# A change to a kernel

A Trainium2 kernel in raw Bass. Each change is traced through the code before it is run; then its result is given, and at the end why.

## The inputs

From the reference program:

~~~python
D_MODEL = 2048
BATCH = 1
SEQ = 256
DEPTH = 1
D_MIX = D_MODEL
D_POOL = D_MIX // 2
POOL_WINDOWS = (2, 4, 8, 16)
N_POOL_GROUPS = len(POOL_WINDOWS)
POOL_GROUP = D_POOL // N_POOL_GROUPS
D_ATTN = D_MIX - D_POOL
HEAD_DIM = 128
N_HEADS = D_ATTN // HEAD_DIM
IDX_HEADS = 16
IDX_DIM = 64
TOPK_MAX = 256
Q_BLOCK = 128
D_FF = 5632
CONV_WIDTH = 3
EPS = 1e-6
D_IN = D_POOL + 3 * D_ATTN + IDX_HEADS * IDX_DIM + IDX_DIM + IDX_HEADS
DEPTH_2 = 2
N_MIXERS = 2
N_FOX_LAYERS = (DEPTH_2 + 1) // 2
N_RET_LAYERS = DEPTH_2 // 2
FOX_HEAD_DIM = 128
FOX_HEADS = D_MODEL // FOX_HEAD_DIM
FOX_WIDTH = FOX_HEADS * FOX_HEAD_DIM
FOX_BLOCK = 128
FOX_IN_COLS = 4 * FOX_WIDTH + FOX_HEADS
RET_QK_DIM = 256
RET_HEADS = D_MODEL // RET_QK_DIM
RET_V_DIM = 2 * RET_QK_DIM
RET_QK_WIDTH = RET_HEADS * RET_QK_DIM
RET_V_WIDTH = RET_HEADS * RET_V_DIM
RET_CHUNK = 128
RET_IN_COLS = 2 * RET_QK_WIDTH + 2 * RET_V_WIDTH
ROPE_BASE = 10000.0
LN_EPS = 1e-5
GN_EPS = 1e-6
QK_EPS = 1e-6
def setup_inputs(seed=0):
    out = dict(first_inputs(seed))
    for name, value in second_inputs(seed + 1).items():
        if name != "x":
            out[name + "_2"] = value
    return out
def setup_inputs(seed=0):
    import zlib
    import numpy as np
    out = dict(_drawn_inputs(seed))
    spreads = {}
    factors = {'pool_scale': 4.675,
     'q_norm_g': 8.0,
     'k_norm_g': 8.0,
     'ffn_norm_g': 4.061,
     'conv_b': 8.0,
     'fox_b_f_2': 3.858,
     'fox_q_gain_2': 8.0,
     'fox_k_gain_2': 8.0}
    for name, (base, spread) in spreads.items():
        noise = np.random.default_rng([zlib.crc32(name.encode()), seed]).standard_normal(out[name].shape)
        drawn = base * np.exp(spread * noise) if base else spread * noise
        out[name] = jnp.asarray(drawn.astype(out[name].dtype))
    for name, factor in factors.items():
        out[name] = (out[name] * factor).astype(out[name].dtype)
    return out
~~~

## The kernel

This version passes the check below. Parts that the changes do not touch are left out, as marked.

~~~python
import numpy as np
import concourse.bass as bass
from concourse import mybir
from contextlib import ExitStack
F32 = mybir.dt.float32
F32R = mybir.dt.float32r
ALU = mybir.AluOpType
ACT = mybir.ActivationFunctionType
AX = mybir.AxisListType.X
P = 128
S = 256
TOK = S // P
# ... lines 13 to 52 left out
TAIL = 3 * TAIL_STRIDE + 6
HALF_AT = 8
RET_STRIDE, RET_TAIL_STRIDE = 10, 8
V_LO_AT = 25
TURN_AT, RET_TURN_AT = 26, 29
# ... lines 58 to 64 stand in the diff
OUT_PARTS = ((0, 0, D // 2), (0, D // 2, D // 2), (1, 0, D // 2), (1, D // 2, COL), (1, 3 * COL, COL))
L1_CHUNKS = 16 + 2 + 16 + 24 + 16 + 24 + 8 + 8
L1_BLOCKS = 2 + 1 + 2 + 3 + 8 + 3 + 4 + 8
FFN_IN, FFN_OUT = 2 * CH, NOUT * 2
FOX_IN, FOX_OUT = 4 * CH, NOUT * 2
# ... lines 70 to 86 left out
    def at(self, k=0, times=1):
        v = (self.base + k) * times
        return v if self.i is None else self.i * (self.per * times) + v
# ... lines 90 to 95 left out
def constants():
# ... lines 97 to 111 left out
    return {
# ... lines 113 to 116 left out
        "decay": np.ascontiguousarray(dec.reshape(P, -1), dtype=np.float32),
    }
def mixers_kernel(nc, x, x_cols, w_in_narrow, fox_w_forget, w_in, pool_w, w_out, w_up, w_down, fox_w_in, fox_b_f, fox_w_out,
# ... lines 120 to 122 left out
    with ctx:
        def sb(name, shape, dt=F32):
            return ctx.enter_context(nc.sbuf_tensor(name, shape, dt))
        def sem(name):
            return ctx.enter_context(nc.semaphore(name))
# ... lines 128 to 138 left out
        qk_at = nc.sbuf_base
# ... lines 140 to 143 left out
        s_sb = sb("s_sb", [P, 3 * P])
# ... lines 145 to 147 left out
        p_sb = heads[:, S:S + 3 * P]
        pT = heads[:, S + 3 * P:S + 6 * P]
# ... lines 150 to 188 left out
        arena_at = nc.sbuf_base
# ... lines 190 to 202 left out
        c_dram = nc.dram_tensor("forget_sums", [FOX_HEADS, S], F32)
        rp = arena[:, 4096:6144]
        up_turned = z[:, 2:4, :, :].rearrange("p a t (f b c) -> p a t f b c", f=4, b=P // QUAD)
        qkT = qk[:].rearrange("p t h c -> p (t h c)").rearrange("p (g s) -> p g s", g=8)
        def squares_of(buffer):
# ... lines 208 to 213 stand in the diff
        def square(squares, k, g0, n):
            b, a = k % 4, k // 4
            out = qkT[QUAD * b:QUAD * (b + 1), g0:g0 + n, :].rearrange("p g (t a c) -> p t a g c", t=TOK, a=4)[:, :, a]
            return out, squares[QUAD * a:QUAD * (a + 1), :, g0:g0 + n, b, :]
        def rounded(name, at, *shape):
            return nc.alloc_sbuf_tensor_at(name, [P, *shape], F32R, offset=at)
        v_hi = rounded("v_hi", z_at + 2 * TOK * COL * 4, RET_PAIR, TOK, COL)
# ... lines 221 to 226 stand in the diff
        M = [mix_banks[:, b, :] for b in range(4)]
        G_FFN, G_POOL, G_Q, G_K, G_FQ, G_FK, G_LG, G_LB = 0, 16, 24, 25, 26, 27, 28, 44
        G_FOX4 = 60
        VECTORS = 68
        raw_full = [sem(f"raw_full{k}") for k in range(RAW)]
# ... lines 232 to 260 left out
        want, got, added, pc = sem("power_want"), sem("power_got"), sem("power_added"), sem("power_const")
        W_RET = 4 + FOX_GROUPS + 1
        class Att:
            def __init__(self, p):
                self.gated = sem(p + "gated")
                self.tanh = sem(p + "tanh")
# ... lines 267 to 273 stand in the diff
                self.s_mm, self.maxed, self.exped = sem(p + "s_mm"), sem(p + "maxed"), sem(p + "exped")
                self.p_mm, self.p_sb = sem(p + "p_mm"), sem(p + "p_sb")
                self.normal, self.y_sb = sem(p + "normal"), sem(p + "y_sb")
                self.y_mm, self.y_hi, self.y_lo = sem(p + "y_mm"), sem(p + "y_hi"), sem(p + "y_lo")
        att, fox = Att("att_"), Att("fox_")
        r_rot, r_gated, r_tanh = sem("r_rot"), sem("r_gated"), sem("r_tanh")
# ... lines 280 to 283 left out
        r_v_lo, r_s_parts = sem("r_v_lo"), sem("r_s_parts")
        r_t, r_y, r_y_mm, r_hi, r_lo = (sem("r_" + n) for n in ("t", "y", "y_mm", "hi", "lo"))
# ... lines 286 to 312 left out
        def _(sp):
# ... lines 314 to 332 left out
            def x_rows(k):
                c = slice(k * COL, (k + 1) * COL)
# ... lines 335 to 412 left out
        def _(pool):
            def load(dst, src, s):
                pool.dma_start(dst, src).then_inc(s, 16)
            def power(k, o, i_, eps, folded=0):
# ... lines 417 to 419 left out
                nc.gpsimd.tensor_tensor(o, i_, pconst[:, c:c + 1].to_broadcast([P, n]), ALU.add).then_inc(added, 1)
# ... lines 421 to 462 left out
            pool.wait_ge(fox.biased, FOX_HEADS)
# ... lines 464 to 483 left out
        def _(pe):
            def mm(o, l, r, start, stop):
                return nc.tensor.matmul(o, l, r, start=start, stop=stop)
# ... lines 487 to 500 left out
            def high_first(g, b, c):
                pe.wait_ge(lo_done, g.at(1))
                slot = g.base % SPLIT
                def high(k):
                    for t in range(TOK):
                        xh = x_hi[:, KC * c + k, t * P:(t + 1) * P]
                        mm(acc[b][t][:], xh, w_hi[:, slot, k * COL:(k + 1) * COL], c == 0 and k == 0, False)
                        mm(acc[b][t][:], xh, w_lo[:, slot, k * COL:(k + 1) * COL], False, False)
                def low(k):
                    for t in range(TOK):
                        done = mm(acc[b][t][:], x_lo[:, KC * c + k, t * P:(t + 1) * P],
# ... lines 512 to 554 left out
            def xt(phase, j):
# ... lines 556 to 563 left out
                for k in range(2):
                    for t in range(TOK):
                        apart = phase == 3 and j == 0
                        c = t * P if apart else k * S + t * P
                        done = nc.tensor.transpose(M[3 * k if apart else j % 4][:, c:c + P],
                                                   res[:, t, (2 * j + k) * P:(2 * j + k + 1) * P], ident[:])
                    if apart and k == 0:
                        done.then_inc(ln_first_t, 1)
                done.then_inc(xt_mm, 1)
            def warm(n, lhs, rhs):
                for _ in range(n):
                    mm(M[2][:, 0:P], lhs, rhs, True, True)
            def last_rows(g, blk, y0):
# ... lines 577 to 579 left out
                for t in range(TOK):
                    for k in range(KC):
                        wh, wl = w_hi[:, slot, k * COL:(k + 1) * COL], w_lo[:, slot, k * COL:(k + 1) * COL]
                        yh, yl = y_hi[:, y0 + k, t * P:(t + 1) * P], y_lo[:, y0 + k, t * P:(t + 1) * P]
                        mm(acc[par][t][:], yh, wh, k == 0, False)
                        mm(acc[par][t][:], yh, wl, False, False)
                        done = mm(acc[par][t][:], yl, wh, False, k == KC - 1)
# ... lines 587 to 596 left out
            def narrow_block(g, blk, n, kk):
# ... lines 598 to 600 left out
                for c in range(KT // kk):
                    pe.wait_ge(lo_done, g.at(c + 1))
                    slot = (g.base + c) % SPLIT
                    for k in range(kk):
                        wh, wl = w_hi[:, slot, k * n:k * n + P], w_lo[:, slot, k * n:k * n + P]
                        t = c * kk + k
                        mm(o, wh, x_hi[:, t, :], t == 0, False)
                        mm(o, wl, x_hi[:, t, :], False, False)
                        done = mm(o, wh, x_lo[:, t, :], False, t == KT - 1)
                    done.then_inc(used, 1)
            def forget_block(g, blk):
# ... lines 612 to 616 left out
                for k in range(KT):
                    w = w_hi[:, g.base % SPLIT, k * FORGET_PAD:k * FORGET_PAD + n]
                    mm(o, w, x_hi[:, k, :], k == 0, False)
                    done = mm(o, w, x_lo[:, k, :], False, k == KT - 1)
                done.then_inc(used, 1)
            none = lambda s: None
            def att_step(A, what, n, h, group, blk0):
                if what == "T":
                    if A is fox:
# ... lines 626 to 634 left out
                elif what == "S":
                    if A is fox:
# ... lines 637 to 640 left out
                    q, k = (qkT[:, h, :], qkT[:, GROUP + h, :]) if A is fox else (qT[:, 0, :], kT[:, 0, :])
                    if h > 0:
                        pe.wait_ge(A.maxed, n.at())
                    for t in range(TOK):
                        o = M[1][:, t * P:(1 + 2 * t) * P]
                        done = mm(o, q[:, t * P:(t + 1) * P], k[:, 0:(t + 1) * P], True, True)
                    done.then_inc(A.s_mm, 1)
                elif what == "PT":
                    pe.wait_ge(A.normal, n.at(1))
                    if h > 0:
                        pe.wait_ge(A.p_sb, n.at())
# ... lines 652 to 668 stand in the diff
                        if s - late - stride * h in at:
                            att_step(A, at[s - late - stride * h], n.plus(h), h, group, blk0)
                return step
            def att_tail(g, blk, y0, step, y0_last, lo, phase):
                for s in range(TAIL):
# ... lines 674 to 682 left out
            def columns_block(g, free, banks, step, slot=0, phase=None, halved=False, first=FIRST_HALF):
                def part(c, order):
                    at = (g.base + c) % SPLIT
                    for n, (k, half) in enumerate(order):
# ... lines 687 to 693 left out
                        for f in (2 * half, 2 * half + 1):
                            cols_of = slice(k * COL + f * P, k * COL + (f + 1) * P)
                            o = banks[:, f, :].rearrange("p (a s) -> p a s", a=2)
                            if kt > 0:
                                mm(o[:, 0, :], w_lo[:, at, cols_of], x_hi[:, kt, :], False, False)
                            done = mm(o, w_hi[:, at, cols_of], x_both[:, :, kt, :], kt == 0, kt == KT - 1)
                            if kt == 0:
                                mm(o[:, 0, :], w_lo[:, at, cols_of], x_hi[:, kt, :], False, False)
                    return done
                def long_first(c):
                    at = (g.base + c) % SPLIT
                    def high(k):
                        kt = c * KC + k
                        for f in range(NOUT):
                            w = w_hi[:, at, k * COL + f * P:k * COL + (f + 1) * P]
                            mm(banks[:, f, :].rearrange("p (a s) -> p a s", a=2), w, x_both[:, :, kt, :], kt == 0, False)
                    def low(k):
                        for f in range(NOUT):
                            w = w_lo[:, at, k * COL + f * P:k * COL + (f + 1) * P]
                            done = mm(banks[:, f, 0:S], w, x_hi[:, c * KC + k, :], False, False)
# ... lines 714 to 755 left out
            def spread(s):
                if s == 13:
                    pe.wait_ge(v_full, 16)
                    pe.wait_ge(d_full, 1)
                    mm(acc[1][0][:, 0:S], ones[:], diag, True, True).then_inc(rbc_mm, 1)
# ... lines 761 to 763 left out
            def indexer(s):
# ... lines 765 to 779 left out
                for t in range(TOK):
                    for h in pair:
                        half = slice(IDX_DIM * (h % 2), IDX_DIM * (h % 2 + 1))
                        done = mm(M[h % 2][:, t * P:(1 + 2 * t) * P], qiT[half, h // 2, t * P:(t + 1) * P],
# ... lines 784 to 788 left out
            def pool_step(s):
                t = s - POOL_AT
                if 0 <= t < 8:
# ... lines 792 to 797 left out
                    for k in range(2):
                        done = mm(M[t % 2][:, 0:S], pw[:, 2 * (t // 2) + k, (t % 2) * P:(t % 2 + 1) * P],
# ... lines 800 to 813 left out
            def scales(s):
                if s == 4:
                    pe.wait_ge(d_full, 2)
                    mm(M[3][:, 0:S], ones[:], diag, True, True).then_inc(rbc_mm, 1)
# ... lines 818 to 856 left out
            def fox_group(i):
# ... lines 858 to 860 left out
                step = att_slots(fox, n, Count(i - 1), blk, STRIDE, SQUARES_AT, HEAD_LATE)
                for b in range(3):
                    in_block(g.plus(8 * b), blk.plus(b), step, 8 * b)
                if i < FOX_GROUPS - 1:
                    in_block(g.plus(24), blk.plus(3), step, 24)
                    pe.wait_ge(fox.y_lo, n.at(4))
# ... lines 867 to 869 left out
                pe.wait_ge(fox.y_lo, n.at(4))
                step = att_slots(fox, Count(FOX_HEADS - 4), Count(FOX_GROUPS - 1), blk.plus(5), TAIL_STRIDE)
                att_tail(g.plus(32), blk.plus(5), 0, step, 4, (fox.y_lo, FOX_HEADS), 3)
            for i in range(1, FOX_GROUPS):
                fox_group(i)
            def ret_step(what, n, h, group, blk0, tail):
                if what == "S":
                    if h == 0:
                        all_out(pe, blk0)
# ... lines 879 to 890 stand in the diff
                    pe.wait_ge(r_v_lo, n.at(1))
                    if h > 0:
                        pe.wait_ge(r_t, n.at())
                    for c, bank, t in ((0, 0, 0), (1, 1, 0), (2, 1, 1)):
                        sh, sl = s_hi[:, c * P:(c + 1) * P], s_lo[:, c * P:(c + 1) * P]
                        vh, vl = v_hi[:, h, t, :], v_lo[:, h, t, :]
                        mm(M[bank][:], sh, vh, c < 2, False)
                        mm(M[bank][:], sh, vl, False, False)
                        done = mm(M[bank][:], sl, vh, False, c != 1)
                    done.then_inc(r_o_mm, 1)
                elif what == "Y":
# ... lines 902 to 949 left out
            def rows_out(t, nb):
# ... lines 951 to 955 left out
                for c in range(2):
# ... lines 957 to 960 left out
                    for k in range(KC):
# ... lines 962 to 964 left out
                        mm(o, xh, wh, kt == 4, False)
                        mm(o, xh, wl, False, False)
                        done = mm(o, xl, wh, False, kt == 7)
# ... lines 968 to 972 left out
        def _(act):
            def a_(o, i_, f, **kw):
                return nc.scalar.activation(o, i_, f, **kw)
            def split(g, k):
# ... lines 977 to 985 left out
                a_(hi, raw[:, g.base % RAW, :], ACT.Copy).then_inc(hi_done, 1)
            def drain(g, blk, zb, free=(), rms=False, to=z):
# ... lines 988 to 991 left out
                for t in range(TOK):
                    done = a_(to[:, zb, t, :], acc[par][t][:], ACT.Copy, **({"scale": rs[:, t:t + 1]} if rms else {}))
                done.then_inc(drained[par], 1)
            def xt_out(phase, j):
# ... lines 996 to 1004 left out
                if phase == 3:
# ... lines 1006 to 1014 left out
                    a_(x_hi[:, 2 * j:2 * j + 2, :].rearrange("p k s -> p (k s)"), tq[:, j % 2, :], ACT.Copy)\
# ... lines 1016 to 1021 left out
                if phase == 2:
                    a_(x_hi[:, 2 * j:2 * j + 2, :].rearrange("p k s -> p (k s)"), M[j % 4][:], ACT.Copy)\
# ... lines 1024 to 1026 left out
                for k in range(2):
                    c = 2 * j + k
                    src = M[j % 4][:, k * S:(k + 1) * S] if phase else xT[:, c, :]
                    done = a_(x_hi[:, c, :], src, ACT.Copy, scale=gain[:, c:c + 1])
                done.then_inc(xt_hi, 1)
            def squares(phase, t):
# ... lines 1033 to 1039 left out
            def first_block(phase, g):
# ... lines 1041 to 1050 left out
                for s in range(CH):
# ... lines 1052 to 1055 left out
                    elif phase == 1 and s < 6:
                        squares(phase, s - 4)
# ... lines 1058 to 1062 left out
            def att_step(A, what, n, h, gq, gk, squares):
                m = Count(h) if A is fox else n
                if what == "E":
                    act.wait_ge(A.qk_mm, n.at(1))
                    if h > 0:
                        act.wait_ge(A.s_mm, n.at())
                    a_(qT[:, 0, :], M[0][:, 0:S], ACT.Copy, scale=gains[:, gq:gq + 1])
                    a_(kT[:, 0, :], M[0][:, S:2 * S], ACT.Copy, scale=gains[:, gk:gk + 1]).then_inc(A.qk_sb, 1)
# ... lines 1071 to 1077 stand in the diff
                        c = slice(t * P, (1 + 2 * t) * P)
                        done = a_(p_sb[:, c], s_sb[:, c], ACT.Exp, bias=nmax[:, t:t + 1], accum_out=sums[:, t:t + 1])
                    done.then_inc(A.exped, 1)
                elif what == "C":
                    act.wait_ge(A.p_mm, m.at(1))
                    if h > 0:
                        act.wait_ge(A.y_mm, n.at())
                    a_(pT, M[2][:, 0:3 * P], ACT.Copy).then_inc(A.p_sb, 1)
# ... lines 1086 to 1098 stand in the diff
                    for h in range(GROUP):
                        m, r = n.plus(h), s - late - STRIDE * h
                        if r == 7:
                            act.wait_ge(fox.y_sb, m.at(1))
                            a_(y_hi[:, y0 + h, :], y_att, ACT.Copy).then_inc(fox.y_hi, 1)
                        elif r == 2:
                            att_step(fox, "P", m, h, G_FQ, G_FK, True)
                        elif r in P_MOVES:
                            p_move(m, h, P_MOVES[r])
                return step
            def att_slots(A, n, gq, gk, y0, gated, stride=STRIDE, late=0):
                def step(s):
                    s = s - late
                    for h in sorted(range(GROUP), key=lambda h: (s - stride * h != 2, h)):
# ... lines 1113 to 1115 left out
                        elif r == (5 if gated else 4):
                            act.wait_ge(*((A.y_sb, m.at(1)) if gated else (A.y_mm, m.at(1))))
                            a_(y_hi[:, y0 + h, :], y_att if gated else M[3][:, 0:S], ACT.Copy).then_inc(A.y_hi, 1)
                return step
            def fox_move(group):
                def step(s):
                    for k in range((s - TURN_AT) * TURN_PER_SLOT, (s + 1 - TURN_AT) * TURN_PER_SLOT):
                        if not 0 <= k < 16:
                            continue
                        if k == 0:
                            act.wait_ge(fox.turned, group.at(1, TOK))
                        out, src = square(fox_turned, k, 0, GROUP)
                        a = k // 4
                        done = a_(out, src, ACT.Copy,
                                  scale=gains[QUAD * a:QUAD * (a + 1), G_FOX4 + k % 4:G_FOX4 + k % 4 + 1])
                        if k == 15:
                            done.then_inc(fox.q_moved, 1)
                return step
            def ret_move(group):
                def step(s):
                    if RET_TURN_AT <= s < RET_TURN_AT + 8:
                        for k in range(2 * (s - RET_TURN_AT), 2 * (s - RET_TURN_AT) + 2):
                            if k == 0:
                                act.wait_ge(r_turned, group.at(1, TOK))
                            done = a_(*square(ret_turned, k, 0, 8), ACT.Copy)
                        if k == 15:
                            done.then_inc(r_qk_act, 1)
                    if s == QK_HI_AT:
                        act.wait_ge(r_qk_act, group.at(0, 2) + 1)
                        for g in range(0, 8, 4):
                            done = a_(qk_hi[:, g:g + 4, :], qkT[:, g:g + 4, :], ACT.Copy)
# ... lines 1147 to 1170 left out
            a_(sums[:], ones[:, 0:TOK], ACT.Copy)
            def by_halves(j):
                for k in range(KC):
                    kt = j * KC + k
                    act.wait_ge(first_x if kt == 0 else x_full[j], 16)
                    a_(x_hi[:, kt, :], xT[:, kt, :], ACT.Copy, scale=att_gain[:, kt:kt + 1])\
                        .then_inc(xt_hi if k else first_hi, 1)
                    act.wait_ge(raw_full[j] if k else (first_raw, second_raw)[j], 16)
                    c = slice(k * COL, (k + 1) * COL)
                    a_(w_hi[:, j, c], raw[:, j, c], ACT.Copy).then_inc(hi_done if k else first_hi, 1)
            def copy_low(out, banks, g, done):
                act.wait_ge(*g)
                a_(out, banks[:, :, S:2 * S], ACT.Copy).then_inc(done, 1)
            def spread(s):
                if s in (8, 9):
                    squares(0, s - 8)
# ... lines 1187 to 1189 left out
                if s == 15:
                    act.wait_ge(rbc_mm, 1)
                    a_(rbc, acc[1][0][:, 0:S], ACT.Copy).then_inc(rbc_sb, 1)
# ... lines 1193 to 1202 left out
            a_(kwT[0:NARROW, :], acc[0][0][0:NARROW, 0:S], ACT.Copy).then_inc(drained[0], 1)
# ... lines 1204 to 1215 left out
            def pool_step(s):
                t = s - POOL_AT
                if 0 <= t < 8:
                    act.wait_ge(py_mm, t + 1)
                    a_(y_hi[:, t, :], M[t % 2][:, 0:S], ACT.Copy, scale=gains[:, G_POOL + t:G_POOL + t + 1])\
# ... lines 1221 to 1237 left out
            drain(Count(98), Count(18), 2, [(att.y_mm, 4)], rms=True)
# ... lines 1239 to 1242 left out
            def copy_out(g, pair):
                act.wait_ge(used, g.at())
                act.wait_ge(u_conv[1], pair.at(0, 2))
                a_(up[1][:, :, 2:S + 2], mix_banks[:, :, S:2 * S], ACT.Copy).then_inc(u_copied, 1)
# ... lines 1247 to 1272 left out
            def high(n, y0, f=0, nf=4):
                act.wait_ge(u_act, n.at(1))
                a_(flat(y_hi[:, y0 + f:y0 + f + nf, :]), flat(conv[1][:, f:f + nf, :]), ACT.Copy).then_inc(u_hi, 1)
# ... lines 1276 to 1322 left out
            def scales(s):
                if s == 6:
                    act.wait_ge(rbc_mm, 2)
                    a_(rbc, M[3][:, 0:S], ACT.Copy).then_inc(rbc_sb, 1)
# ... lines 1327 to 1375 left out
            def gate_move(i, blk):
                def step(s):
                    s = s - GATE_AT
                    if s == 0:
                        block_out(act, blk)
                        if i > 0:
                            act.wait_ge(fox.y_sb, 4 * i)
                    if 0 <= s < 4:
# ... lines 1384 to 1386 left out
                        if s == 3:
                            done.then_inc(fox.gate_moved, 1)
                    elif s == 4:
                        act.wait_ge(fox.gate_moved, i + 1)
# ... lines 1391 to 1394 left out
            def fox_group(i):
# ... lines 1396 to 1401 left out
                drain(g.plus(8), blk, 0, [(fox.turned, i * TOK)])
# ... lines 1403 to 1405 left out
                drain(g.plus(24), blk.plus(2), 2, [(fox.y_mm, i * 4)])
# ... lines 1407 to 1411 left out
                act.wait_ge(fox.y_sb, 4 * i)
# ... lines 1413 to 1436 left out
            def ret_slots(n):
                def one(h, r):
# ... lines 1439 to 1452 left out
                    elif r == Y_PART_AT:
                        act.wait_ge(r_y_moved, m.at(1))
                        a_(y_hi[:, 4 * h:4 * h + 4, :], y_cols, ACT.Copy, scale=0.5).then_inc(r_hi, 1)
# ... lines 1456 to 1510 left out
        def _(v):
# ... lines 1512 to 1537 left out
            def split_part(g, n):
                v.wait_ge(hi_done, g.at(1))
                hi, lo = parts(g)
                c = slice(n * COL, (n + 1) * COL)
# ... lines 1542 to 1544 left out
            def add_out(g, blk, nb, sums_too=False, banks=None):
# ... lines 1546 to 1549 left out
                for t in range(TOK):
                    c = slice(nb * COL, (nb + 1) * COL)
                    if sums_too:
                        done = add_and_sum(t, nb, acc[par][t][:])
                    else:
                        done = V.tensor_tensor(res[:, t, c], acc[par][t] if banks is None else banks[:, 2 * par + t, :],
                                               res[:, t, c], ALU.add)
                done.then_inc(drained[par], 1)
            def add_and_sum(t, nb, o):
                c = slice(nb * COL, (nb + 1) * COL)
                return V.scalar_tensor_tensor(res[:, t, c], o, 1.0, res[:, t, c], ALU.mult, ALU.add,
# ... lines 1561 to 1615 left out
            def ln_moments(k):
                mean, away = mv[:, :, 0:1].rearrange("p t o -> p (t o)"), ln_stat[:, 2, :]
                link(V.tensor_reduce(ln_stat[:, 1, :], ln_sums[:], AX, ALU.add))
                link(V.scalar_tensor_tensor(away, ln_stat[:, 1, :], D ** -1.5, ln_stat[:, 0, :], ALU.mult, ALU.add))
                link(V.scalar_tensor_tensor(away, away, float(D), away, ALU.mult, ALU.mult))
                v.wait_ge(ln_square, 1)
                link(V.tensor_reduce(ln_stat[:, 3, :], ln_squares[:, :, 0:NOUT - 1], AX, ALU.add))
                link(V.scalar_tensor_tensor(away, ln_stat[:, 3, :], LN_EPS, away, ALU.add, ALU.subtract))
                V.tensor_scalar(mean, ln_stat[:, 1, :], 1.0 / D, None, ALU.mult)
                v.wait_ge(ln_square, 2)
                V.tensor_tensor(mv[:, :, 1:2].rearrange("p t o -> p (t o)"),
                                ln_squares[:, :, NOUT - 1:NOUT].rearrange("p t o -> p (t o)"), away, ALU.add)\
                    .then_inc(want, 1)
                v.wait_ge(want, k + 1)
            def norm_qk(A, link, part, zr, k):
                t = part % 2
                q = z[:, 0:2, t, :]
                if part < 2:
# ... lines 1634 to 1637 left out
                    done = V.tensor_reduce(ssq[:, 8 * t:8 * t + 8], sq.rearrange("p (h c) -> p h c", c=HD), AX, ALU.add)
# ... lines 1639 to 1641 left out
                else:
# ... lines 1643 to 1648 left out
                    if A is fox:
                        link(done)
                        V.transpose(fox_turned[:, t].rearrange("p g b c -> p (g b c)"),
                                    qk[:, t, :, :].rearrange("p h c -> p (h c)")).then_inc(fox.turned, 1)
# ... lines 1653 to 1655 left out
            def att_slots(A, n, y0, forget, head0, mask, stride=STRIDE, late=0, squares=False):
                def one(h, r):
                    m = n.plus(h)
                    if r == 0 and forget:
                        for t in range(TOK):
                            c = slice(t * P, (1 + 2 * t) * P)
# ... lines 1662 to 1664 left out
                    elif r == 1:
# ... lines 1666 to 1670 left out
                        for t in range(TOK):
                            c = slice(t * P, (1 + 2 * t) * P)
                            if forget:
                                sc = c_nat[:, bass.ds(head0 + (t * FOX_HEADS + h), 1)]
                                done = V.scalar_tensor_tensor(s_sb[:, c], M[1][:, c], sc, mask[:, c], ALU.add, ALU.add)
                            else:
                                done = V.scalar_tensor_tensor(s_sb[:, c], M[1][:, c], HD ** -0.5, mask[:, c], ALU.mult, ALU.add)
                        Chain(A.masked, m, 1).link(done)
                        for t in range(TOK):
                            done = V.reduce_max(nmax[:, t:t + 1], s_sb[:, t * P:(1 + 2 * t) * P], AX, negate=True)
                        done.then_inc(A.maxed, 1)
                    elif r == 2:
                        v.wait_ge(A.exped, m.at(1))
                        Chain(A.inverse, m, 1).link(V.reciprocal(rinv[:], sums[:]))
                        for t in range(TOK):
                            c = slice(t * P, (1 + 2 * t) * P)
                            done = V.tensor_scalar(p_sb[:, c], p_sb[:, c], rinv[:, t:t + 1], 0.5 if forget else 1.0,
                                                   ALU.mult, ALU.mult)
                        done.then_inc(A.normal, 1)
                        if squares:
# ... lines 1691 to 1697 stand in the diff
                            v.wait_ge(A.y_lo, m.at())
                        V.tensor_tensor(y_att, M[3][:, 0:S], gate_cols[:, h, :], ALU.mult).then_inc(A.y_sb, 1)
                    elif r == (7 if squares else 5 if forget else 4):
                        v.wait_ge(A.y_hi, m.at(1))
                        y = y_att if forget else M[3][:, 0:S]
                        low = V.tensor_tensor(y_lo[:, y0 + h, :], y, y_hi[:, y0 + h, :], ALU.subtract)
                        low.then_inc(A.y_lo, 1)
                def step(s, parts=range(8)):
                    s = s - late
# ... lines 1707 to 1757 left out
            def by_halves(j):
                for k in range(KC):
# ... lines 1760 to 1770 left out
                    c = slice(k * COL, (k + 1) * COL)
                    V.tensor_tensor(w_lo[:, j, c], raw[:, j, c], w_hi[:, j, c], ALU.subtract)\
                        .then_inc(lo_done if k else first_lo, 1)
            def qi_sum(b, banks):
                v.wait_ge(qi_copied, b + 1)
                q = qiT[:, 4 * b:4 * b + 4, :]
                V.tensor_tensor(q, banks[:, :, 0:S], q, ALU.add).then_inc(drained[b], 1)
# ... lines 1778 to 1795 left out
            def indexer(s):
# ... lines 1797 to 1812 left out
                for h in INDEX_AT.get(s, ()):
# ... lines 1814 to 1816 left out
                    for t in range(TOK):
                        c = slice(t * P, (1 + 2 * t) * P)
                        done = V.scalar_tensor_tensor(isc[:, c], rel[:, h % 2, c], w_idx[:, t, h:h + 1], isc[:, c],
                                                      ALU.mult, ALU.add)
# ... lines 1821 to 1823 left out
            def pool_sum(b, n):
# ... lines 1825 to 1827 left out
                V.tensor_tensor(u, acc_banks[:, f:f + 2, 0:S], u, ALU.add)\
# ... lines 1829 to 1833 left out
            def topk(s):
                if s == 0:
                    v.wait_ge(rel_add, 16)
                    v.wait_ge(c_full, 16 * 5)
                    link(V.tensor_tensor(isc, isc, causal[:], ALU.add))
                if s < 16 and s % 2 == 0:
                    for t in range(TOK):
                        c = slice(t * P, (1 + 2 * t) * P)
                        done = V.max(top8[:, t, :], isc[:, c])
                    link(done)
                elif s < 16:
                    for t in range(TOK):
                        c = slice(t * P, (1 + 2 * t) * P)
# ... lines 1847 to 1855 left out
                def at(x, p, back=0):
                    return x[:, f:4, p - back:p - back + S]
# ... lines 1858 to 1925 left out
            def columns_out(blk):
                v.wait_ge(u_copied, 1)
                u = up[1][:, :, 2:S + 2]
                V.tensor_tensor(u, mix_banks[:, :, 0:S], u, ALU.add).then_inc(drained[blk.base % 2], 1)
# ... lines 1930 to 1953 left out
            def gated(pair):
                v.wait_ge(u_tanh, pair.at(1))
                V.scalar_tensor_tensor(flat(th), flat(th), 1.0, flat(conv[0]), ALU.add, ALU.mult).then_inc(u_r, 1)
# ... lines 1957 to 2061 left out
            V.scalar_tensor_tensor(fT[:, 0, :], acc[par][0][0:FOX_HEADS, 0:S], bfc[:, 0:1], fT[:, 3, :],
                                   ALU.add, ALU.add).then_inc(drained[par], 1)
            block_out(v, Count(FOX_B + 1))
            def forget(s):
                if s == 10:
                    v.wait_ge(f_step, 4)
                    link(V.scalar_tensor_tensor(fT[:, 3, :], fT[:, 0, :], 0.0, fT[:, 2, :], ALU.min, ALU.subtract))
                    V.tensor_tensor_scan(cT, fT[:, 3, :], fT[:, 4, :], 0.0, ALU.add, ALU.add).then_inc(c_ready, 1)
# ... lines 2070 to 2073 left out
            def k_move(group):
                def step(s):
                    for k in range((s - TURN_AT) * TURN_PER_SLOT, (s + 1 - TURN_AT) * TURN_PER_SLOT):
                        if not 0 <= k < 16:
                            continue
                        if k == 0:
                            v.wait_ge(fox.turned, group.at(1, TOK))
                        done = V.tensor_copy(*square(fox_turned, k, GROUP, GROUP))
                        if k == 15:
                            done.then_inc(fox.k_moved, 1)
                return step
            def group_norm(group, zr):
                return both(norm_step(fox, Chain(fox_norm, group, NORM_LINKS).link, zr, 18, group.plus(4)), k_move(group))
            first_group = both(forget, group_norm(Count(0), Count(FOX_B + 2)))
            slots(g.plus(9), 23, first_group, 8)
            def gate(t_sem, g_sem, zb, n):
                v.wait_ge(t_sem, n)
                t = z[:, zb, :, :].rearrange("p t c -> p (t c)")
                V.scalar_tensor_tensor(t, tmp[:, 0:TOK * COL], 1.0, t, ALU.add, ALU.mult).then_inc(g_sem, 1)
                v.wait_ge(g_sem, n)
            def gate_turn(g, blk, group):
                v.wait_ge(used, g.at())
                v.wait_ge(fox.q_moved, group + 1)
                v.wait_ge(fox.k_moved, group + 1)
# ... lines 2098 to 2100 left out
            def gate_later(n):
                def step(s):
                    if s == GATE_AT + 5:
                        gate(fox.tanh, fox.gated, 3, n)
                return step
            def gate_sum(blk, n):
# ... lines 2107 to 2109 left out
                V.tensor_tensor(half, acc_banks[:, 2 * par:2 * par + 2, 0:S], half, ALU.add).then_inc(drained[par], 1)
# ... lines 2111 to 2114 left out
            def fox_group(i):
                g = Count(FOX_0 + 1 + FOX_IN - per, per, i)
                blk = Count(FOX_B + 5 - FOX_PER, FOX_PER, i)
                step = both(att_slots(fox, Count(-4, 4, i), 0, True, i * 4 - 4, pen, STRIDE, HEAD_LATE, True),
# ... lines 2119 to 2130 left out
                gate(fox.tanh, fox.gated, 3, i + 1)
            for i in range(1, FOX_GROUPS):
                fox_group(i)
            att_tail(Count(RET_0 - 2 * FOX_OUT), Count(RET_B - 12),
                     att_slots(fox, Count(12), 4, True, 12, pen, TAIL_STRIDE), 3)
# ... lines 2136 to 2148 left out
            V.tensor_scalar(tq[:, 0, S:2 * S], M[3][:, 0:S], column(G_LG, 1), column(G_LB, 1), ALU.mult, ALU.add)\
                .then_inc(ln_first_aff, 1)
            v.wait_ge(ln_first_hi, 1)
            link(V.tensor_scalar(tq[:, 0, 0:S], M[0][:, 0:S], column(G_LG, 0), column(G_LB, 0), ALU.mult, ALU.add))
# ... lines 2153 to 2160 left out
            def rotate(group, zr):
                ch = Chain(r_rot_chain, group, 7)
                def step(s):
                    if s == QK_LO_AT:
                        v.wait_ge(r_qk_act, group.at(1, 2))
                        for x in range(0, 8, 4):
                            done = V.tensor_tensor(qk_lo[:, x:x + 4, :], qkT[:, x:x + 4, :], qk_hi[:, x:x + 4, :], ALU.subtract)
# ... lines 2168 to 2187 left out
                    done = V.tensor_tensor(dst[:, :, 1, :], m[:, 2, a], m[:, 3, a], ALU.add)
# ... lines 2189 to 2194 left out
            def ret_slots(n, head0, tail=False):
# ... lines 2196 to 2198 left out
                        one(h, s - stride * h)
                def one(h, r):
                    m = n.plus(h)
                    if r == 2:
                        v.wait_ge(r_s_mm, m.at(1))
# ... lines 2204 to 2212 stand in the diff
                        if h > 0:
                            v.wait_ge(r_y, m.at())
                        ch = Chain(r_chain, m, 1)
                        for t in range(TOK):
                            done = V.bn_stats(stats[:, t, 0, :], M[t][:])
# ... lines 2218 to 2257 left out
            def residual(s):
                if s in (8, 10, 12, 14):
# ... lines 2260 to 2265 left out
                    else:
                        link(V.scalar_tensor_tensor(res[:, t, :], gbc[:, 1, :], ALPHA, res[:, t, :], ALU.mult, ALU.add))
# ... lines 2268 to 2292 left out
            def row_add_out(t, nb):
                v.wait_ge(row_mm, NOUT * t + nb + 1)
                c = slice(nb * COL, (nb + 1) * COL)
                if t == 0:
                    V.scalar_tensor_tensor(res[:, t, c], row_bank(nb), 1.0, res[:, t, c], ALU.mult, ALU.add,
                                           accum_out=row_sums[:, t, nb:nb + 1]).then_inc(row_add, 1)
                    return
                V.tensor_tensor(res[:, t, c], row_bank(nb), res[:, t, c], ALU.add).then_inc(row_add, 1)
# ... lines 2301 to 2305 left out
            def row_means(t):
                v.wait_ge(row_add, NOUT * (t + 1))
                V.tensor_reduce(row_stat[:, t, 0:1], row_sums[:, t, :], AX, ALU.add).then_inc(row_mean, 1)
# ... lines 2309 to 2317 left out
            def row_scale(k):
# ... lines 2319 to 2323 left out
                V.scalar_tensor_tensor(res[:, t, c:c + n], centred(t, c, n), row_stat[:, t, 3:4], gbc[:, 1, c:c + n],
                                       ALU.mult, ALU.add).then_inc(out_ready, 1)
# ... lines 2326 to 2385 left out
~~~

## The check

Each version is built for the chip and then run in the instruction-level simulator with its race detector on. The run must end, and the outputs must be finite and agree with the reference within bounds. A version can fail by a data race, a semaphore race, a deadlock, NaN or inf, wrong values, a read of memory that it has not written, or a refusal by the build. The simulator fills memory that was never written with NaN and refuses most reads of bytes that still belong to an earlier tile.

## Change 1, to the kernel above

~~~diff
--- before.py
+++ after.py
@@ -58,7 +58,7 @@
 QK_HI_AT, QK_LO_AT = 37, 38
 TURN_PER_SLOT = 4
 HEAD_LATE = 1
-P_MOVES = {3: range(0, 6), 4: range(6, 11), 5: range(11, 16)}
+P_MOVES = {3: range(0, 4), 4: range(4, 8)}
 GATE_AT = 1
 Y_MOVE_AT, Y_PART_AT = 8, 14
 QUAD = 32
@@ -208,6 +208,10 @@
             return buffer.rearrange("p (t g b c) -> p t g b c", t=TOK, g=8, b=P // QUAD)
         fox_turned, ret_turned = squares_of(spare), squares_of(rp)
         p_turned = kT[:].rearrange("p a s -> p (a s)")[:, 0:3 * P].rearrange("p (c b q) -> p c b q", c=3, b=P // QUAD)
+        def p_square(k):
+            a, b = k // 4, k % 4
+            out = pT[QUAD * b:QUAD * (b + 1)].rearrange("p (c a q) -> p c a q", c=3, a=4)[:, :, a]
+            return out, p_turned[QUAD * a:QUAD * (a + 1), :, b, :]
         gate_turned = z[:, 4, :, :].rearrange("p t (f b c) -> p t f b c", f=GROUP, b=P // QUAD)
         y_turned = z[:, 4:6, :, :].rearrange("p h t (k b c) -> p h t k b c", k=4, b=P // QUAD)
         y_cols = heads[:].rearrange("p (k s) -> p k s", k=4)
@@ -221,6 +225,9 @@
         v_lo = rounded("v_lo", arena_at, RET_PAIR, TOK, COL)
         s_hi, s_lo = (rounded(n, arena_at + D * 4 + k * 3 * P * 4, 3 * P) for k, n in enumerate(("s_hi", "s_lo")))
         qk_hi, qk_lo = rounded("qk_hi", arena_at + 4096 * 4, 8, S), rounded("qk_lo", qk_at, 8, S)
+        apart = (arena_at - qk_at) // 4 + 4096
+        qk_parts = rounded("qk_parts", arena_at + (4096 + 8 * S - 2 * apart) * 4, 2, apart)[:, :, apart - 8 * S:]\
+            .rearrange("p a (g s) -> p a g s", g=8)
         acc_banks = ctx.enter_context(nc.psum_tensor("acc", [P, 4, COL], F32))
         mix_banks = ctx.enter_context(nc.psum_tensor("mix", [P, 4, COL], F32))
         acc = [[acc_banks[:, 2 * b + t, :] for t in range(TOK)] for b in range(2)]
@@ -267,7 +274,7 @@
                 self.masked, self.inverse = sem(p + "masked"), sem(p + "inverse")
                 if p == "fox_":
                     self.turned, self.q_moved, self.k_moved = (sem(p + n) for n in ("turned", "q_moved", "k_moved"))
-                    self.gate_moved, self.p_turned = sem(p + "gate_moved"), sem(p + "p_turned")
+                    self.gate_moved, self.p_step = sem(p + "gate_moved"), sem(p + "p_step")
                 else:
                     self.normed, self.qk_mm, self.qk_sb = (sem(p + n) for n in ("normed", "qk_mm", "qk_sb"))
                 self.biased = sem(p + "biased")
@@ -652,17 +659,19 @@
                     for c in range(3):
                         done = nc.tensor.transpose(M[2][:, c * P:(c + 1) * P], p_sb[:, c * P:(c + 1) * P], ident[:])
                     done.then_inc(A.p_mm, 1)
-                elif what == "V":
+                else:
                     if h == 0:
                         all_out(pe, blk0)
                     pe.wait_ge(A.p_sb, n.at(1))
+                    if what == "VS":
+                        pe.wait_ge(A.p_step, n.at(1, 2))
                     if h > 0:
                         pe.wait_ge(*((A.y_sb, n.at()) if A is fox else (A.y_lo, n.at())))
                     v = z[:, 2, :, h * HD:(h + 1) * HD]
                     mm(M[3][:, 0:S], v[:, 0, :], pT[:, 0:2 * P], True, False)
                     mm(M[3][:, P:S], v[:, 1, :], pT[:, 2 * P:3 * P], False, True).then_inc(A.y_mm, 1)
             ATT_AT = {0: "T", 1: "S", 3: "PT", 4: "V"}
-            SQUARES_AT = {1: "S", 6: "V"}
+            SQUARES_AT = {1: "S", 6: "VS"}
             def att_slots(A, n, group, blk0, stride=STRIDE, at=ATT_AT, late=0):
                 def step(s):
                     for h in range(GROUP):
@@ -879,12 +888,17 @@
                     pe.wait_ge(r_qk_lo, group.at(1))
                     if h > 0 and tail:
                         pe.wait_ge(r_lo, n.at())
-                    for o, keys, queries in ((M[2][:, 0:S], slice(0, P), slice(0, S)), (M[2][:, S:S + P], slice(P, S), slice(P, S))):
-                        for dt in range(2):
-                            q, k = 2 * h + dt, 4 + 2 * h + dt
-                            mm(o, qk_hi[:, k, keys], qk_hi[:, q, queries], dt == 0, False)
-                            mm(o, qk_hi[:, k, keys], qk_lo[:, q, queries], False, False)
-                            done = mm(o, qk_lo[:, k, keys], qk_hi[:, q, queries], False, dt == 1)
+                    early, late = slice(0, P), slice(P, S)
+                    low_high = M[2][:, S:2 * S].rearrange("p (a s) -> p a s", a=2)
+                    for dt in range(2):
+                        q, k = 2 * h + dt, 4 + 2 * h + dt
+                        mm(M[2][:, 0:S], qk_hi[:, k, early], qk_hi[:, q, :], dt == 0, False)
+                        mm(M[2][:, 0:S], qk_hi[:, k, early], qk_lo[:, q, :], False, False)
+                        mm(M[2][:, 0:S], qk_lo[:, k, early], qk_hi[:, q, :], False, dt == 1)
+                    for dt in range(2):
+                        q, k = 2 * h + dt, 4 + 2 * h + dt
+                        mm(low_high, qk_hi[:, k, late], qk_parts[:, :, q, late], dt == 0, False)
+                        done = mm(low_high[:, 0, :], qk_lo[:, k, late], qk_hi[:, q, late], False, dt == 1)
                     done.then_inc(r_s_mm, 1)
                 elif what == "O":
                     pe.wait_ge(r_st, n.at(1))
@@ -1071,7 +1085,7 @@
                 elif what == "P":
                     act.wait_ge(A.maxed, n.at(1))
                     if h > 0 and squares:
-                        act.wait_ge(A.p_turned, n.at())
+                        act.wait_ge(A.p_step, n.at(0, 2))
                     elif h > 0:
                         act.wait_ge(A.p_mm, m.at())
                     for t in range(TOK):
@@ -1086,13 +1100,11 @@
             def p_move(n, h, ks):
                 for k in ks:
                     if k == 0:
-                        act.wait_ge(fox.p_turned, n.at(1))
+                        act.wait_ge(fox.p_step, n.at(0, 2) + 1)
                         if h > 0:
                             act.wait_ge(fox.y_mm, n.at())
-                    a, b = k // 4, k % 4
-                    out = pT[QUAD * b:QUAD * (b + 1)].rearrange("p (c a q) -> p c a q", c=3, a=4)[:, :, a]
-                    done = a_(out, p_turned[QUAD * a:QUAD * (a + 1), :, b, :], ACT.Copy)
-                    if k == 15:
+                    done = a_(*p_square(k), ACT.Copy)
+                    if k == 7:
                         done.then_inc(fox.p_sb, 1)
             def squares_slots(n, y0, late):
                 def step(s):
@@ -1691,7 +1703,16 @@
                             v.wait_ge(A.normal, m.at(1))
                             if m.some():
                                 v.wait_ge(A.p_sb, m.at())
-                            V.transpose(p_turned.rearrange("p c b q -> p (c b q)"), p_sb).then_inc(A.p_turned, 1)
+                            V.transpose(p_turned.rearrange("p c b q -> p (c b q)"), p_sb).then_inc(A.p_step, 1)
+                    elif r in P_MOVES and squares:
+                        if r == 3:
+                            v.wait_ge(A.p_step, m.at(0, 2) + 1)
+                            if h > 0:
+                                v.wait_ge(A.y_mm, m.at())
+                        for k in P_MOVES[r]:
+                            done = V.tensor_copy(*p_square(8 + k))
+                        if r == 4:
+                            done.then_inc(A.p_step, 1)
                     elif r == (6 if squares else 4) and forget:
                         v.wait_ge(A.y_mm, m.at(1))
                         if h > 0:
@@ -2204,9 +2225,15 @@
                         if h > 0:
                             v.wait_ge(r_o_mm, m.at())
                         decay = table[:, bass.ds((head0 + h) * (3 * P), 3 * P)]
-                        V.tensor_tensor(s_hi[:], M[2][:, 0:3 * P], decay, ALU.mult)
-                        V.tensor_tensor(s_sb[:], M[2][:, 0:3 * P], decay, ALU.mult).then_inc(r_s_parts, 1)
-                        v.wait_ge(r_s_parts, m.at(1))
+                        V.tensor_copy(s_sb[:, S:], M[2][:, S + P:2 * S]).then_inc(r_s_parts, 1)
+                        V.tensor_tensor(s_hi[:, 0:S], M[2][:, 0:S], decay[:, 0:S], ALU.mult)
+                        V.tensor_tensor(s_sb[:, 0:S], M[2][:, 0:S], decay[:, 0:S], ALU.mult)
+                        v.wait_ge(r_s_parts, m.at(0, 3) + 1)
+                        V.tensor_tensor(s_sb[:, S:], M[2][:, S:S + P], s_sb[:, S:], ALU.add).then_inc(r_s_parts, 1)
+                        v.wait_ge(r_s_parts, m.at(0, 3) + 2)
+                        V.tensor_tensor(s_hi[:, S:], s_sb[:, S:], decay[:, S:], ALU.mult)
+                        V.tensor_tensor(s_sb[:, S:], s_sb[:, S:], decay[:, S:], ALU.mult).then_inc(r_s_parts, 1)
+                        v.wait_ge(r_s_parts, m.at(1, 3))
                         V.tensor_tensor(s_lo[:], s_sb[:], s_hi[:], ALU.subtract).then_inc(r_st, 1)
                     elif r == 4:
                         v.wait_ge(r_o_mm, m.at(1))
~~~

### Trace

1. The hunks, in order.
 - `P_MOVES` shrinks from 16 moves over r=3,4,5 to 8 moves over r=3,4.
 - `p_square(k)` is new: a piece of `pT` as output, a piece of `p_turned` (in `kT`) as input.
 - `apart` and `qk_parts` are new: an F32R alias at a computed SBUF offset, sliced and viewed as `p a g s`.
 - Semaphore `fox.p_turned` becomes `fox.p_step`.
 - PE: `elif what == "V"` becomes `else`, with an extra `p_step` wait for "VS"; `SQUARES_AT` names "VS" at 6.
 - PE retention "S": the late half now fills `M[2][:, S:2S]`, through `low_high`.
 - ACT "P" waits `p_step` at 2n; `p_move` waits 2n+1 and increments `p_sb` at k=7.
 - DVE attention: the transpose increments `p_step`, and a new branch copies k=8..15.
 - DVE retention: three increments of `r_s_parts` per head, with `s_sb` and `s_hi` done in two column parts.

2. Coverage of `pT`. ACT runs k=0..3 at r=3 and k=4..7 at r=4, so a is 0 and 1. DVE runs `p_square(8 + k)`, k=8..11 then 12..15, so a is 2 and 3. Output is partitions 32b..32b+31, columns c*128+32a..+31. For k=0 that is partitions 0-31, columns 0-31, 128-159 and 256-287; for k=9 (a=2, b=1) partitions 32-63, columns 64-95 of each c; for k=15 partitions 96-127, columns 96-127 of each c. The 16 pieces tile `pT` once and the two engines write disjoint columns. A 32x32 block transpose puts key 32b+i, query 32a+q at partition 32a+i, block b, column q, which is what `p_square` reads. Each copy has one SBUF input, so the different start quadrants of input and output do not form the two-input hang that the Trainium skill's VectorE page describes.

3. Semaphore `p_step`. Head m=0: transpose makes it 1, the k=15 copy makes it 2. ACT waits `n.at(0, 2) + 1` = 1, DVE waits 1, PE waits `n.at(1, 2)` = 2. Head m=5: the values are 11 and 12, and the waits 11, 11 and 12. The last squares head, m=11: 23 and 24. Both increments come from DVE in order, and the second cannot precede the wait on the first. No different increment can meet a wait.

4. Could a buffer be overwritten early? `p_turned`: the next transpose waits `A.p_sb` for ACT's reads. DVE's own reads of it end before `p_step` 2m+2, which ACT's next "P" waits for with h>0 before `exped`, which DVE waits before normalising. At h=0 the chain is the PE wait on `p_step`, then `y_mm`, which DVE waited at r=6. `pT`: the new DVE branch waits `A.y_mm` at m for h>0, and for h=0 the previous group's r=6 wait did that. `p_sb`: ACT's exponent waits 2n, past the transpose. PE reads `pT` after `p_sb` n+1 and `p_step` 2n+2, so both writers are covered. These orders all close by waits.

5. Does the unsquared path still work? `att` has no `p_step`; its PE table holds "V", which never touches it. The fox tail uses `ATT_AT` and squares False, so `elif r in P_MOVES and squares` falls through to the r=4 branch. The `else` is reached only by "V" and "VS" in the printed tables.

6. Is there a cycle? PE's "VS" at slot 6 needs DVE's slot 4. The slot before it, 3, waits its own `p_step` and the previous head's `y_mm`, already needed at DVE's r=6 of that head and at ACT's k=0. Nothing there needs PE's slot 6 of the same head. No cycle is visible.

7. Address of `qk_parts`. Base is arena_at + (4096 + 2048 - 2*apart)*4. Row a of the slice begins at base + (a*apart + apart - 2048)*4. For a=0 this is arena_at + 16384 - 4*apart; with 4*apart = arena_at - qk_at + 16384 it is `qk_at`, the start of `qk_lo`. For a=1 it is arena_at + 16384, the start of `qk_hi`. Each slice row has 2048 elements, 8 x 256. The tensor ends at arena_at + 24576, the end of `rp`. Its unused head starts at qk_at - 4*(apart - 2048); whether this is nonnegative rests on left-out allocations. The step `apart` must fit 16 bits for the same operand; the left-out sizes decide that as well.

8. Who writes the bytes? Row 1 by ACT through `qk_hi`, row 0 by DVE through `qk_lo`, both F32R at those same addresses. PE waits `r_qk_lo` before reading, and `qk_lo` is itself computed from `qk_hi`, so both are written. No access touches the padding.

9. PSUM in "S". The first group, columns 0:256, gets three products for dt=0 and 1. Then `low_high` with start at dt=0 clears the bank's bits by the Trainium skill's PSUM page, after the first group has ended, so its data stays. Half 0 receives k_hi*q_lo, half 1 receives k_hi*q_hi, both 128 columns; then `low_high[:, 0, :]` adds k_lo*q_hi. dt=1 adds onto set bits. Half 1 has no stop: could that matter? `last_mm` has no hardware effect by the same page, and passing "V" leaves columns 0:P of `M[3]` without a stop too. Total width is 256+256=512 columns, one bank.

10. DVE retention. The copy takes `M[2][:, 384:512]` to `s_sb[:, 256:384]`, value 3m+1. The sum adds `M[2][:, 256:384]`, one PSUM input only, value 3m+2. Two products with `decay[:, 256:384]` follow: `s_hi` first, then `s_sb` in place, value 3m+3. Head 0 waits 1, 2, 3; head 3 waits 10, 11, 12; head 7 waits 22, 23, 24. Every fresh read of `s_sb` follows a wait. `s_hi` reads the undecayed sum before the in-place product writes it. The columns 0:256 writes are unsignalled but precede later increments of the same queue, with the final wait before `s_lo`.

11. Could PE's next "S" write `M[2]` while DVE reads? All bank reads precede `s_lo` and its `r_st`; PE's "O" waits `r_st` n+1. The slot order of "S" against "O" is in left-out lines and not altered. `s_hi` and `s_lo` reuse stays guarded by `r_o_mm`. The products summed equal the old ones, differing only in rounding order.

12. Weighing. No printed line shows a fault. The riskiest new access is the `qk_parts` operand: its addresses land exactly on `qk_lo` and `qk_hi`, and `pe.wait_ge(r_qk_lo, group.at(1))` orders it. A build refusal over the alias offset or step is the remaining risk. The forecast is a pass.

Verdict before the run: it passes the check (chance of passing: 80 in 100).

### Result

The version read memory that it had not written, or went out of bounds.

~~~text
RuntimeError: Attempt to read data for sbuf tensor qk_parts_55 (id: 55) accessed memory that's potentially conflicting with
  - qk_hi_53 (line 223, 
~~~

## Trying a fix

The message says that a read through `qk_parts_55` meets bytes held by `qk_hi_53`; it is cut after `line 223`, the `alloc_sbuf_tensor_at` line inside `rounded` once four lines were added above it. ACT writes the high parts through `qk_hi` and DVE the low parts through `qk_lo`, but the new PE line reads `qk_parts[:, :, q, late]`. Step 7's arithmetic puts row 1 at `arena_at + 16384`, exactly `qk_hi`, and row 0 at `qk_at`, exactly `qk_lo`. The addresses agree and the wait on `r_qk_lo` orders the accesses, yet the bytes belong to other allocations. The added `qk_parts` allocation and its read set the refusal off. A repair must give writers and readers one tensor. Making `qk_hi` and `qk_lo` rows of `qk_parts` mends both halves and every user, and keeps the joined matmul.

~~~diff
--- before.py
+++ after.py
@@ -225,8 +225,8 @@
         v_lo = rounded("v_lo", arena_at, RET_PAIR, TOK, COL)
         s_hi, s_lo = (rounded(n, arena_at + D * 4 + k * 3 * P * 4, 3 * P) for k, n in enumerate(("s_hi", "s_lo")))
-        qk_hi, qk_lo = rounded("qk_hi", arena_at + 4096 * 4, 8, S), rounded("qk_lo", qk_at, 8, S)
         apart = (arena_at - qk_at) // 4 + 4096
         qk_parts = rounded("qk_parts", arena_at + (4096 + 8 * S - 2 * apart) * 4, 2, apart)[:, :, apart - 8 * S:]\
             .rearrange("p a (g s) -> p a g s", g=8)
+        qk_lo, qk_hi = qk_parts[:, 0], qk_parts[:, 1]
         acc_banks = ctx.enter_context(nc.psum_tensor("acc", [P, 4, COL], F32))
         mix_banks = ctx.enter_context(nc.psum_tensor("mix", [P, 4, COL], F32))
~~~

Each view keeps its old address, its shape of 8 by 256 and its F32R type, so printed slices and waits stay valid. ACT, DVE and PE now name one allocation, which closes the refusal. The risk is that this allocation also spans live tensors between the rows: a check that takes the whole span of the two-row read would still refuse it. `v_lo`, `s_hi` and `rp` already share `arena` apparently without such trouble, so a pass is more likely. Chance of passing: 77 in 100.

The patched version passed the check.

The run confirms that one allocation for writers and reader satisfies the check, and that a read of two rows far apart in it is not refused for what lies between them. It proves nothing about a chip, on which the patched version was not run. The patch only quiets the check: addresses, instructions and waits stay as they were. It gives up nothing of the change.

## Why change 1 failed

The simulator goes by tensor: it refuses most reads under one allocation of bytes written under another, even at equal addresses. The rule comes from the check's text, which refuses most reads of bytes that still belong to an earlier tile. Before the change each product of the retention "S" step read its parts under the names that ACT and VectorE wrote. The intended bytes are written and the wait precedes the read, so only the checker objects.

The trace in hindsight. Step 8 went wrong. It says "Row 1 by ACT through `qk_hi`, row 0 by DVE through `qk_lo`, both F32R at those same addresses", and concludes "so both are written". That holds of the bytes, but not of the operand as the simulator sees it: the step took matching addresses for a written operand, although the check refuses "most reads of bytes that still belong to an earlier tile".

Step 12 says "No printed line shows a fault", which is false by this check. It called the `qk_parts` operand the riskiest access, but closed it with the `r_qk_lo` wait. A wait orders the engines and does not change which tensor owns the bytes. Its remaining worry was a build refusal over offset or step; the run got past the build, and the patched version passes with that same offset and step.

To carry over. When a change adds a tensor at a computed offset over existing tensors in order to read them in one operand, check that the writers of those bytes write through that same tensor; equal addresses and a wait do not satisfy this simulator.
